# A change to a kernel

A Trainium2 kernel in Tile. Each change is traced through the code before it is run; then its result is given, and at the end why.

## The inputs

From the reference program:

~~~python
D_MODEL = 1024
BATCH = 1
SEQ = 256
DEPTH = 1
CHUNK = 64
Q_BLOCK = 128
FOX_HEAD_DIM = 128
N_FOX_HEADS = D_MODEL // FOX_HEAD_DIM
FOX_WIDTH = N_FOX_HEADS * FOX_HEAD_DIM
SGU_GROUP_DIM = 128
N_SGU_GROUPS = D_MODEL // SGU_GROUP_DIM
SGU_WIDTH = N_SGU_GROUPS * SGU_GROUP_DIM
SGU_LEN = 128
D_FF = 4 * D_MODEL
RMS_EPS = 1e-6
LN_EPS = 1e-5
COL_Q = 0
COL_K = COL_Q + FOX_WIDTH
COL_V = COL_K + FOX_WIDTH
COL_F = COL_V + FOX_WIDTH
COL_U = COL_F + N_FOX_HEADS
COL_SV = COL_U + SGU_WIDTH
COL_GA = COL_SV + SGU_WIDTH
COL_GB = COL_GA + D_MODEL
IN_WIDTH = COL_GB + D_MODEL
kernel_name = "fox_gmlp_gated_macaron_block"
_drawn_inputs = setup_inputs
def setup_inputs(seed: int = 0) -> dict:
    key = jax.random.key(seed)
    ks = jax.random.split(key, 24)
    L, D, F = DEPTH, D_MODEL, D_FF
    nrm = lambda k, shape, fan_in: jax.random.normal(k, shape, jnp.float32) * (fan_in ** -0.5)
    gain = lambda k, shape: 1.0 + 0.05 * jax.random.normal(k, shape, jnp.float32)
    return {
        "x": jax.random.normal(ks[0], (BATCH, SEQ, D), jnp.float32),
        "ffn1_pre_g": gain(ks[1], (L, D)),
        "ffn1_w_gate": nrm(ks[2], (L, D, F), D),
        "ffn1_w_up": nrm(ks[3], (L, D, F), D),
        "ffn1_w_down": nrm(ks[4], (L, F, D), F),
        "ffn1_post_g": gain(ks[5], (L, D)),
        "mix_pre_g": gain(ks[6], (L, D)),
        "w_in": nrm(ks[7], (L, D, IN_WIDTH), D),
        "b_forget": jax.random.uniform(ks[8], (L, N_FOX_HEADS), jnp.float32, 2.0, 6.0),
        "sgu_ln_g": gain(ks[9], (L, SGU_WIDTH)),
        "sgu_ln_b": 0.02 * jax.random.normal(ks[10], (L, SGU_WIDTH), jnp.float32),
        "sgu_w_s": nrm(ks[11], (L, N_SGU_GROUPS, SGU_LEN, SGU_LEN), SGU_LEN),
        "sgu_b_s": 1.0 + 0.02 * jax.random.normal(ks[12], (L, N_SGU_GROUPS, SGU_LEN), jnp.float32),
        "w_out": nrm(ks[13], (L, D, D), D),
        "mix_post_g": gain(ks[14], (L, D)),
        "ffn2_pre_g": gain(ks[15], (L, D)),
        "ffn2_w_gate": nrm(ks[16], (L, D, F), D),
        "ffn2_w_up": nrm(ks[17], (L, D, F), D),
        "ffn2_w_down": nrm(ks[18], (L, F, D), F),
        "ffn2_post_g": gain(ks[19], (L, D)),
    }
def setup_inputs(seed=0):
    import zlib
    import numpy as np
    out = dict(_drawn_inputs(seed))
    spreads = {}
    factors = {'sgu_ln_g': 2.715, 'sgu_ln_b': 6.899, 'sgu_b_s': 5.957, 'ffn2_post_g': 3.609}
    for name, (base, spread) in spreads.items():
        noise = np.random.default_rng([zlib.crc32(name.encode()), seed]).standard_normal(out[name].shape)
        drawn = base * np.exp(spread * noise) if base else spread * noise
        out[name] = __import__('jax').numpy.asarray(drawn.astype(out[name].dtype))
    for name, factor in factors.items():
        out[name] = (out[name] * factor).astype(out[name].dtype)
    return out
~~~

## The kernel

This version passes the check below. Lines that stand in the diff are not repeated here, as marked.

~~~python
from contextlib import ExitStack
import numpy as np
import concourse.bass as bass
import concourse.tile as tile
from concourse import mybir
from concourse._compat import with_exitstack
F32 = mybir.dt.float32
F32R = mybir.dt.float32r
AF = mybir.ActivationFunctionType
ALU = mybir.AluOpType
AX = mybir.AxisListType
PSUM = bass.MemoryType.PSUM
P = 128
D = 1024
T = 256
NT = T // P
FF = 4096
NF = FF // P
KT = D // P
H = 8
HD = 128
# ... lines 22 to 41 stand in the diff
        return psum.tile([P, 512], F32, tag="ps", name=name)
    def mid_tile(shape, name):
        return mid.tile(shape, F32, tag="m", name=name)
    x = const.tile([P, NT, D], F32, name="x")
    for t in range(NT):
        nc.sync.dma_start(out=x[:, t, :], in_=a["x"][t])
    xT = const.tile([P, KT, NT, 2, P], F32R, name="xT")
    ident = const.tile([P, P], F32, name="ident")
    power = const.tile([P, 4], F32, name="power")
    nc.vector.memset(power, -0.5)
    def gain(name, by=D):
        g = gains.tile([P, D], F32, tag="g", name=f"g_{name}")
        for c in range(0, D, by):
            nc.sync.dma_start(out=g[:, c:c + by], in_=a[name][:, c:c + by].broadcast_to([P, by]))
        return g
    def split(hi, lo, src):
        return [nc.scalar.copy(out=hi, in_=src),
                nc.vector.tensor_tensor(out=lo, in0=src, in1=hi.bitcast(F32), op=ALU.subtract)]
    def in_order(instructions):
        last = {}
        for i in instructions:
            if i.ins.engine in last:
                tc.add_manual_dep(i.ins, last[i.ins.engine], mybir.DependencyInfo(
                    mybir.DependencyClass.NoSync, mybir.DependencyReason.DATA), reason="in_order")
            last[i.ins.engine] = i.ins.name
    def load(src, name, parts=1):
        raw = raws.tile([P, 2048], F32, tag="raw", name=f"raw_{name}")
        for c in range(0, 2048, 2048 // parts):
# ... lines 70 to 89 stand in the diff
    def tick():
        now = [e for e in pending if e[0] <= 1]
        pending[:] = [e for e in pending if e[0] > 1]
        for e in pending:
            e[0] -= 1
        for e in now:
            e[1]()
    def square_sum(srcs, name, vector=None):
        ms = small.tile([P, 2], F32, tag="ms", name=f"ms_{name}")
        for c, src in enumerate(srcs):
            if vector is not None and c == 1:
                junk = mid_tile([P, 512], f"junk_{name}{c}")
                vector.append(nc.vector.scalar_tensor_tensor(out=junk, in0=src, scalar=1.0 / D, in1=src, op0=ALU.mult,
                                                             op1=ALU.mult, accum_out=ms[:, c:c + 1]))
                continue
            junk = small.tile([P, 512], mybir.dt.bfloat16, tag="junk", name=f"junk_{name}{c}", bufs=1)
            nc.scalar.activation(out=junk, in_=src, func=AF.Square, scale=1.0 / 32.0, accum_out=ms[:, c:c + 1])
        return ms
    def rstd(ms, name, trace=None):
        r = small.tile([P, 1], F32, tag="r", name=f"r_{name}")
        done = [nc.gpsimd.tensor_scalar(out=r, in0=ms[:, 0:1], scalar1=ms[:, 1:2], scalar2=RMS_EPS, op0=ALU.add,
                                        op1=ALU.add),
                nc.gpsimd.tensor_tensor(out=r, in0=r, in1=power[:, 0:1], op=ALU.pow)]
        if trace is not None:
            trace.extend(done)
        return r
    def halves(v):
        return [v[:, c * 512:(c + 1) * 512] for c in range(2)]
    def to_xT(t, c, src, name):
        ps = bank(f"tp_{name}{t}{c}")
        for i in range(4):
            nc.tensor.transpose(out=ps[:, i * P:(i + 1) * P], in_=src[:, i * P:(i + 1) * P], identity=ident)
        dst = xT[:, c * 4:c * 4 + 4, t]
        return split(dst[:, :, 0, :], dst[:, :, 1, :], ps.rearrange("p (k c) -> p k c", c=P))
    def normed(t, c, r, g, name):
        hn = mid_tile([P, 512], f"hn_{name}{t}{c}")
        return hn, nc.vector.scalar_tensor_tensor(out=hn, in0=halves(x[:, t])[c], scalar=r, in1=g[c], op0=ALU.mult,
                                                  op1=ALU.mult)
    def pre_norm(t, g, name):
        r = rstd(square_sum(halves(x[:, t]), f"{name}{t}"), f"{name}{t}")
        hs = [normed(t, c, r, halves(g), name)[0] for c in range(2)]
        def go():
            for c in range(2):
                to_xT(t, c, hs[c], name)
        return go
    def post_norm(t, ys, g, half, name):
        ms = square_sum(ys, f"{name}{t}")
        ygs = []
        for c in range(2):
            yg = mid_tile([P, 512], f"yg_{name}{t}{c}")
            nc.vector.scalar_tensor_tensor(out=yg, in0=ys[c], scalar=half, in1=halves(g)[c], op0=ALU.mult, op1=ALU.mult)
            ygs.append(yg)
        r = rstd(ms, f"{name}{t}")
        for xc, yg in zip(halves(x[:, t]), ygs):
            nc.vector.scalar_tensor_tensor(out=xc, in0=yg, scalar=r, in1=xc, op0=ALU.mult, op1=ALU.add)
    def wide(ps, lhs):
        top = ps.rearrange("p (t a c) -> p t a c", a=2, c=P)[:, :, 0, :]
        for k in range(KT):
            hi, lo = lhs(k)
            nc.tensor.matmul(ps, lhsT=hi, rhs=xT[:, k], start=k == 0, stop=False, skip_group_check=True)
            nc.tensor.matmul(top, lhsT=lo, rhs=xT[:, k, :, 0, :], start=False, stop=k == KT - 1, skip_group_check=True)
    def wide_sum(ps, name, scale=1.0):
        pv = ps.rearrange("p (t a c) -> p t a c", a=2, c=P)
        n = pv.shape[1]
        low = mid_tile([P, n, P], f"low_{name}")
        nc.scalar.activation(out=low, in_=pv[:, :, 1, :], func=AF.Copy, scale=scale)
        s = mid_tile([P, n, P], f"s_{name}")
        if scale == 1.0:
            nc.vector.tensor_tensor(out=s, in0=pv[:, :, 0, :], in1=low, op=ALU.add)
# ... lines 159 to 290 stand in the diff
        wf = small.tile([P, KT, H], F32, tag="wf", name="wf", bufs=1)
# ... lines 292 to 304 stand in the diff
            nc.vector.tensor_copy(out=idr[:, 1], in_=mask)
            nc.vector.tensor_tensor(out=pick, in0=ident[0:64, 0:H], in1=ident[0:64, 32:32 + H], op=ALU.add)
            nc.vector.tensor_copy(out=cs, in_=zero[0:64].unsqueeze(2).broadcast_to([64, 3, P]))
        later(FORGET, lambda: forget_gates(wfs, bf, zero, cs))
        return cs, idr, pick
    def forget_gates(wfs, bf, zero, cs):
        fps = bank("fps")
        for k in range(KT):
            nc.tensor.matmul(fps, lhsT=wfs[:, k, :], rhs=xT[:, k], start=k == 0, stop=k == KT - 1)
        fv = fps.rearrange("p (t a c) -> p t a c", t=NT, a=2)
        fl = mid_tile([H, NT, P], "fl")
        fa = mid_tile([H, NT, P], "fa")
        nc.scalar.activation(out=fa, in_=fv[0:H, :, 1], func=AF.Identity, bias=bf)
        nc.vector.tensor_tensor(out=fl, in0=fv[0:H, :, 0], in1=fa, op=ALU.add)
        for part in range(2):
            fa = mid_tile([H, NT, P], f"fa{part}")
            nc.scalar.copy(out=fa, in_=fv[32:32 + H, :, part])
            nc.vector.tensor_tensor(out=fl, in0=fl, in1=fa, op=ALU.add)
        fa = mid_tile([H, NT, P], "fabs")
        nc.vector.scalar_tensor_tensor(out=fa, in0=fl, scalar=-1.0, in1=fl, op0=ALU.mult, op1=ALU.max)
        nc.scalar.activation(out=fa, in_=fa, func=AF.Exp, scale=-1.0)
        nc.scalar.activation(out=fa, in_=fa, func=AF.Ln, bias=1.0)
        nc.vector.tensor_scalar(out=fl, in0=fl, scalar1=-1.0, scalar2=0.0, op0=ALU.mult, op1=ALU.max)
        nc.vector.tensor_tensor(out=fl, in0=fl, in1=fa, op=ALU.add)
        cc = mid_tile([H, NT, P], "cc")
        fl, cf = [v.rearrange("p t c -> p (t c)") for v in (fl, cc)]
        nc.vector.tensor_tensor_scan(out=cf, data0=fl, data1=zero[0:H].broadcast_to([H, NT * P]), initial=0.0,
                                     op0=ALU.add, op1=ALU.add)
        nc.scalar.copy(out=cs[0:H, 0:2], in_=cc)
        nc.vector.tensor_tensor(out=cs[32:32 + H, 0:2], in0=cc, in1=cs[0:H, 0:2].bitcast(F32), op=ALU.subtract)
# ... lines 335 to 349 stand in the diff
                tick()
        return oA
    def scores(h, qk, v, oA, cs, idr, pick):
        q, k = qk
        S = bank(f"S{h}")
        sts = [S[:, 0:128], S[:, 128:384]]
        nc.tensor.matmul(S[:, 0:384], lhsT=pick[:, h:h + 1].broadcast_to([64, P]), rhs=cs, start=True, stop=False,
                         skip_group_check=True)
        nc.tensor.matmul(S[:, 0:256], lhsT=idr[:, 0, :], rhs=idr[:, 1:2, :].broadcast_to([P, 2, P]), start=False,
                         stop=False, skip_group_check=True)
        nc.tensor.matmul(sts[0], lhsT=q[:, 0, :], rhs=k[:, 0, :], start=False, stop=True, skip_group_check=True)
        nc.tensor.matmul(S[:, 128:256], lhsT=q[:, 1, :], rhs=k[:, 1, :], start=False, stop=True, skip_group_check=True)
        nc.tensor.matmul(S[:, 256:384], lhsT=q[:, 1, :], rhs=k[:, 0, :], start=False, stop=True, skip_group_check=True)
        nmx = small.tile([P, NT], F32, tag="nmx", name=f"nmx{h}")
        sm = small.tile([P, NT], F32, tag="sm", name=f"sm{h}")
        pr = mid_tile([P, 384], f"p{h}")
        for t in range(NT):
            nc.vector.tensor_reduce(out=nmx[:, t:t + 1], in_=sts[t], axis=AX.X, op=ALU.max, negate=True)
            nc.scalar.activation(out=pr[:, t * P:t * P + (t + 1) * P], in_=sts[t], func=AF.Exp,
                                 bias=nmx[:, t:t + 1], accum_out=sm[:, t:t + 1])
        rs = small.tile([P, NT], F32, tag="rs", name=f"rs{h}")
        nc.vector.reciprocal(out=rs, in_=sm)
        hc = slice(h * P, (h + 1) * P)
        def turn():
            tp = bank(f"pT{h}")
            for j in range(3):
                js = slice(j * P, (j + 1) * P)
                nc.tensor.transpose(out=tp[:, js], in_=pr[:, js], identity=ident)
            pT = mid_tile([P, 3, P], f"pT{h}")
            nc.scalar.copy(out=pT, in_=tp[:, 0:384].rearrange("p (j c) -> p j c", c=P))
            later(1, lambda: values(pT))
        def values(pT):
            O = bank(f"O{h}")
            nc.tensor.matmul(O[:, 0:P], lhsT=pT[:, 0, :], rhs=v[:, 0, hc], start=True, stop=True, skip_group_check=True)
            nc.tensor.matmul(O[:, P:2 * P], lhsT=pT[:, 1, :], rhs=v[:, 1, hc], start=True, stop=False, skip_group_check=True)
            nc.tensor.matmul(O[:, P:2 * P], lhsT=pT[:, 2, :], rhs=v[:, 0, hc], start=False, stop=True, skip_group_check=True)
            for t in range(NT):
                nc.vector.tensor_scalar_mul(oA[:, t, hc], O[:, t * P:(t + 1) * P], rs[:, t:t + 1])
        later(TURN, turn)
    def mixer(turn_in):
        v = big.tile([P, NT, D], F32, tag="b", name="v")
        def v_done(t, c, ps):
# ... lines 392 to 400 stand in the diff
        bs = const.tile([P, H], F32, name="bs")
        nc.sync.dma_start(out=bs, in_=a["b_s"])
        lng, lnb = gain("sgu_ln_g"), gain("sgu_ln_b")
        vn = big.tile([P, NT, D], F32, tag="b", name="vn")
        def sv_done(t, c, ps):
            g = vn[:, t, c * 512:(c + 1) * 512]
            nc.scalar.activation(out=g, in_=ps, func=AF.Gelu)
            st = small.tile([P, 4, 6], F32, tag="st", name=f"st{t}{c}")
            mv = small.tile([P, 4, 2], F32, tag="mv", name=f"mv{t}{c}")
            for i in range(4):
                nc.vector.bn_stats(out=st[:, i, :], in_=g[:, i * P:(i + 1) * P])
                nc.vector.bn_aggr(out=mv[:, i, :], in_=st[:, i, :])
            rl = small.tile([P, 4], F32, tag="rl", name=f"rl{t}{c}")
            nc.vector.tensor_scalar_add(rl, mv[:, :, 1], LN_EPS)
            nc.gpsimd.tensor_tensor(out=rl, in0=rl, in1=power, op=ALU.pow)
            for i in range(4):
                gi = g[:, i * P:(i + 1) * P]
                cc = slice(c * 512 + i * P, c * 512 + (i + 1) * P)
                nc.vector.scalar_tensor_tensor(out=gi, in0=gi, scalar=mv[:, i, 0:1], in1=lng[:, cc],
# ... lines 420 to 426 stand in the diff
            def mix():
                mx = bank(f"mx{t}{c}")
                for i in range(4):
                    g = c * 4 + i
                    nc.tensor.matmul(mx[:, i * P:(i + 1) * P], lhsT=ws[:, g, :], rhs=vn[:, t, g * P:(g + 1) * P],
                                     start=True, stop=True)
                for i in range(4):
                    g = c * 4 + i
                    gc = slice(g * P, (g + 1) * P)
# ... lines 436 to 448 stand in the diff
                to_xT(t, c, ms[t, c], "m")
        def gb_done(t, c, ps):
            cs = slice(c * 512, (c + 1) * 512)
            sg = mid_tile([P, 512], f"sgb{t}{c}")
            nc.scalar.activation(out=sg, in_=ps, func=AF.Sigmoid)
            nc.vector.tensor_tensor(out=sg, in0=u[:, t, cs], in1=sg, op=ALU.mult)
            nc.vector.tensor_tensor(out=sg, in0=oA[:, t, cs], in1=sg, op=ALU.add)
# ... lines 456 to 462 stand in the diff
            ys[t, c] = ps
            if (t, c) == (0, 0):
                turn_m(1)
            if c == 1:
                post_norm(t, [ys[t, 0], ys[t, 1]], gp, 1.0, "pm")
# ... lines 468 to 474 stand in the diff
    warm = bank("warm")
    for _ in range(WARM):
# ... lines 477 to 483 stand in the diff
    hn = {}
    def norm_of(t, c):
        hn[t, c], i = normed(t, c, rs[t], g, "f1")
        trace.append(i)
# ... lines 488 to 503 stand in the diff
        if not gs:
# ... lines 505 to 526 stand in the diff
def kernel(**inputs):
    import concourse.bacc as bacc
    from concourse.bass_utils import run_bass_kernel_spmd
    i = {k: np.asarray(v) for k, v in inputs.items()}
    w = i["w_in"][0]
    d = D
    cols = {"q": 0, "k": d, "v": 2 * d, "f": 3 * d, "u": 3 * d + H, "sv": 4 * d + H, "ga": 5 * d + H, "gb": 6 * d + H}
    sec = {n: w[:, c:c + (H if n == "f" else d)] for n, c in cols.items()}
    mask = np.where(np.tril(np.ones((P, P), bool)), 0.0, -3e38).astype(np.float32)
    arrays = {
# ... lines 537 to 545 stand in the diff
        "w_o": _sec(i["w_out"][0]),
        "w_s": np.ascontiguousarray(i["sgu_w_s"][0].transpose(2, 0, 1)),
        "b_s": np.ascontiguousarray(i["sgu_b_s"][0].T),
        "b_forget": np.ascontiguousarray(i["b_forget"].reshape(H, 1)),
    }
    for n in ("v", "u", "sv", "ga", "gb"):
        arrays[f"w_{n}"] = _sec(sec[n])
    for n in ("ffn1_pre_g", "ffn1_post_g", "mix_pre_g", "mix_post_g", "ffn2_pre_g", "ffn2_post_g", "sgu_ln_g",
              "sgu_ln_b"):
        arrays[n] = np.ascontiguousarray(i[n].reshape(1, D))
    nc = bacc.Bacc("TRN2", target_bir_lowering=False, num_devices=1)
    feeds, aps = {}, {}
    for n, v in arrays.items():
        feeds[f"in_{n}"] = v
        aps[n] = nc.dram_tensor(f"in_{n}", v.shape, mybir.dt.from_np(v.dtype), kind="ExternalInput").ap()
    out = nc.dram_tensor("out_0", (NT, P, D), F32, kind="ExternalOutput").ap()
    with tile.TileContext(nc) as tc:
        block(tc, aps, out)
    r = run_bass_kernel_spmd(nc, [feeds], core_ids=[0])
    return r.results[0]["out_0"].reshape(1, T, D)
~~~

## The check

Each version is built for the chip and then run in the instruction-level simulator with its race detector on. The run must end, and the outputs must be finite and agree with the reference within bounds. A version can fail by a data race, a semaphore race, a deadlock, NaN or inf, wrong values, a read of memory that it has not written, or a refusal by the build. The simulator fills memory that was never written with NaN and refuses most reads of bytes that still belong to an earlier tile. Tile gives a tile its slot at its first write; tiles of one tag take their slots in the order in which the code first writes them, while other ready work may be reordered; a deadlock over slots is found when the kernel is built. The race detector takes semaphore waits and drains, with what follows from them, as order. Queue order serves between TensorE's matmuls and transposes, except in the row-tile case below; on another engine it does not order a compute instruction's write after an earlier compute instruction's read, whatever the distance. It also counts as data races, when nothing orders them, two engines on one PSUM bank and 32-partition quadrant, reads included; two matmuls from different row tiles of one tiling mode into one bank and quadrant; and two Pool instructions in which different Q7 cores both read or both write the same 16 partitions, the cores being counted from each operand's start partition. A wait on an engine's compute instruction covers its earlier compute instructions. Most reads of SBUF or PSUM bytes last written under another tensor's name are refused, padding included.

## Change 1, to the kernel above

~~~diff
--- before.py
+++ after.py
@@ -22,20 +22,25 @@
 RMS_EPS = 1e-6
 LN_EPS = 1e-5
 SCALE = 1.0 / float(np.sqrt(np.float32(HD)))
-DEFER = 10
+NB = 4
 KEEP = 2
-LEAD = 4
+HOLD = 2
 WARM = 14
 FORGET, SCORES, TURN = 5, 3, 3
+FAST1 = {(b, "u") for b in range(1, NB)}
+FAST2 = {(b, "u") for b in range(1, NB)}
+FASTM = set()
 @with_exitstack
 def block(ctx: ExitStack, tc: tile.TileContext, a: dict, out: bass.AP):
     nc = tc.nc
     const = ctx.enter_context(tc.tile_pool(name="const", bufs=1))
-    raws = ctx.enter_context(tc.tile_pool(name="raws", bufs=3))
-    wts = ctx.enter_context(tc.tile_pool(name="wts", bufs=11))
+    raws = ctx.enter_context(tc.tile_pool(name="raws", bufs=5))
+    wts = ctx.enter_context(tc.tile_pool(name="wts", bufs=4))
     gains = ctx.enter_context(tc.tile_pool(name="gains", bufs=2))
-    mid = ctx.enter_context(tc.tile_pool(name="mid", bufs=12))
+    mid = ctx.enter_context(tc.tile_pool(name="mid", bufs=11))
     big = ctx.enter_context(tc.tile_pool(name="big", bufs=3))
+    part = ctx.enter_context(tc.tile_pool(name="part", bufs=1))
+    aux = ctx.enter_context(tc.tile_pool(name="aux", bufs=1))
     small = ctx.enter_context(tc.tile_pool(name="small", bufs=4))
     psum = ctx.enter_context(tc.tile_pool(name="psum", bufs=8, space=PSUM))
     def bank(name):
@@ -70,20 +75,17 @@
             cs = slice(c, c + 2048 // parts)
             nc.sync.dma_start(out=raw[:, cs], in_=src[:, cs])
         return raw
-    def piece(raw, j, name, trace=None):
-        r = raw[:, j * 1024:(j + 1) * 1024]
-        hi = wts.tile([P, 1024], F32R, tag="hi", name=f"hi_{name}_{j}")
-        lo = wts.tile([P, 1024], F32R, tag="lo", name=f"lo_{name}_{j}")
-        done = split(hi, lo, r)
-        if trace is not None:
-            trace.extend(done)
+    def parts_of(raw, name, parts=1, trace=None):
+        hi = wts.tile([P, 2048], F32R, tag="hi", name=f"hi_{name}")
+        lo = wts.tile([P, 2048], F32R, tag="lo", name=f"lo_{name}")
+        for c in range(0, 2048, 2048 // parts):
+            cs = slice(c, c + 2048 // parts)
+            done = split(hi[:, cs], lo[:, cs], raw[:, cs])
+            if trace is not None:
+                trace.append(done)
         return hi, lo
-    def unit(src, name):
-        raw = load(src, name)
-        return [piece(raw, j, name) for j in range(2)]
-    def view(piece, **kw):
-        (k, n), = kw.items()
-        return [w.rearrange("p (k n) -> p k n", k=n) for w in piece]
+    def quarter(src, name):
+        return parts_of(load(src, name), name)
     pending = []
     def later(n, fn):
         pending.append([n, fn])
@@ -159,132 +161,189 @@
         else:
             nc.vector.scalar_tensor_tensor(out=s, in0=pv[:, :, 0, :], scalar=scale, in1=low, op0=ALU.mult, op1=ALU.add)
         return s
+    def proj(ps, t, w, kh, i, n):
+        for k in range(i * 4 // n, (i + 1) * 4 // n):
+            hi, lo = [v[:, k * 512:(k + 1) * 512] for v in w]
+            for q, (xs, v) in enumerate(((0, hi), (0, lo), (1, hi))):
+                nc.tensor.matmul(ps, lhsT=xT[:, kh * 4 + k, t, xs, :], rhs=v, start=kh == 0 and k == 0 and q == 0,
+                                 stop=kh == 1 and k == 3 and q == 2)
+    def section(src, name, done):
+        for c in range(2):
+            pss = [None, None]
+            for kh in range(2):
+                w = quarter(src[c, kh], f"{name}{c}{kh}")
+                for i in range(2):
+                    for t in range(NT):
+                        if pss[t] is None:
+                            pss[t] = bank(f"{name}{t}{c}")
+                        proj(pss[t], t, w, kh, i, 2)
+                    if kh == 1 and i == 1:
+                        for t in range(NT):
+                            done(t, c, pss[t])
+                    yield
+    def section_by_tile(src, name, done, first=None):
+        ws = {}
+        for t in range(NT):
+            for c in range(2):
+                for kh in range(2):
+                    if (c, kh) not in ws:
+                        ws[c, kh] = first if first and (c, kh) == (0, 0) else quarter(src[c, kh], f"{name}{c}{kh}")
+                ps = bank(f"{name}{t}{c}")
+                for kh in range(2):
+                    proj(ps, t, ws[c, kh], kh, 0, 1)
+                    if kh == 1:
+                        done(t, c, ps)
+                    yield
+    def sums(name):
+        kept = big.tile([P, NT, 2, 512], F32, tag="b", name=f"kept_{name}")
+        for t in range(NT):
+            for c in range(2):
+                hi, lo = [xT[:, c * 4:c * 4 + 4, t, i, :].bitcast(F32) for i in range(2)]
+                nc.vector.tensor_tensor(out=kept[:, t, c].rearrange("p (k c) -> p k c", c=P), in0=hi, in1=lo, op=ALU.add)
+        a11, a12, a21, a22 = [kept[:, i, j] for i in range(2) for j in range(2)]
+        parts = part.tile([P, 4, 4, 2, P], F32R, tag="p", name=f"parts_{name}")
+        v = []
+        for i, (p, q, op) in enumerate(((a21, a22, ALU.subtract), (0, a11, ALU.subtract), (a11, a21, ALU.subtract),
+                                        (a12, 1, ALU.add))):
+            p, q = [v[z] if isinstance(z, int) else z for z in (p, q)]
+            v.append(mid_tile([P, 512], f"sum_{name}{i}"))
+            nc.vector.tensor_tensor(out=v[i], in0=p, in1=q, op=op)
+            split(parts[:, i, :, 0, :], parts[:, i, :, 1, :], v[i].rearrange("p (k c) -> p k c", c=P))
+        return parts
+    def fast(src, name, parts, done):
+        b11, b12, b22, b21 = [load(src[c, kh], f"{name}{c}{kh}") for c, kh in ((0, 0), (1, 0), (1, 1), (0, 1))]
+        def lhs_x(kh, t):
+            return lambda k, xs: xT[:, kh * 4 + k, t, xs, :]
+        def lhs_s(i):
+            return lambda k, xs: parts[:, i, k, xs, :]
+        def product(ps, lhs, raw, nm, start):
+            w = parts_of(raw, f"{name}{nm}")
+            for k in range(4):
+                hi, lo = [z[:, k * 512:(k + 1) * 512] for z in w]
+                for q, (xs, z) in enumerate(((0, hi), (0, lo), (1, hi))):
+                    nc.tensor.matmul(ps, lhsT=lhs(k, xs), rhs=z, start=start and k == 0 and q == 0,
+                                     stop=k == 3 and q == 2, skip_group_check=True)
+        def add(out, p, q):
+            nc.vector.tensor_tensor(out=out, in0=p, in1=q, op=ALU.add)
+        def mixed(nm, p, q, op):
+            o = mid_tile([P, 512], f"{name}{nm}")
+            nc.vector.tensor_tensor(out=o, in0=p, in1=q, op=op)
+            return o
+        a = bank(f"{name}A")
+        product(a, lhs_x(0, 0), b11, "p1", True)
+        p1 = mid_tile([P, 512], f"{name}p1")
+        nc.scalar.copy(out=p1, in_=a)
+        yield
+        add(b11, b11, b12)
+        t2 = raws.tile([P, 2048], F32, tag="raw", name=f"raw_{name}t2")
+        add(t2, b11, b22)
+        b = bank(f"{name}B")
+        product(b, lhs_s(1), t2, "p6", True)
+        u2 = mixed("u2", b, p1, ALU.add)
+        yield
+        product(a, lhs_x(1, 0), b21, "p2", False)
+        done(0, 0, a)
+        yield
+        c = bank(f"{name}C")
+        product(c, lhs_s(0), b11, "p5", True)
+        w = mixed("w", c, u2, ALU.subtract)
+        yield
+        add(b12, b12, b22)
+        d = bank(f"{name}D")
+        product(d, lhs_s(2), b12, "p7", True)
+        done(1, 1, mixed("y11", w, d, ALU.subtract))
+        yield
+        product(c, lhs_s(3), b22, "p3", False)
+        done(0, 1, mixed("y01", c, u2, ALU.subtract))
+        yield
+        add(t2, t2, b21)
+        product(d, lhs_x(1, 1), t2, "p4", False)
+        done(1, 0, mixed("y10", d, u2, ALU.add))
+        yield
     marks = {}
-    def swiglu(gate, up, hT, name):
-        g = wide_sum(gate, f"g{name}")
-        sg = mid_tile([P, NT, P], f"sg{name}")
-        nc.scalar.activation(out=sg, in_=g, func=AF.Silu)
-        u = wide_sum(up, f"u{name}")
-        nc.vector.tensor_tensor(out=u, in0=sg, in1=u, op=ALU.mult)
-        return split(hT[:, :, 0, :], hT[:, :, 1, :], u)[1]
-    def ffn(n, lead, done, turned=None):
-        gu, dn = a[f"gu{n}"], a[f"dn{n}"]
-        hTs, ys, downs = {}, {}, {}
-        def hT_of(f):
-            if f not in hTs:
-                hT4 = big.tile([P, 4, NT, 2, P], F32R, tag="b", name=f"hT{n}_{f}")
-                for i in range(4):
-                    hTs[f + i] = (hT4[:, i], hT4)
-            return hTs[f]
-        def gate_up(f, pieces):
-            pss = [bank(f"g{n}_{f}"), bank(f"u{n}_{f}")]
-            for m in range(2):
-                def lhs(k):
-                    return [w[:, k % 4, m * P:(m + 1) * P] for w in view(pieces[k // 4], k=4)]
-                wide(pss[m], lhs)
-            marks[n, f] = swiglu(pss[0], pss[1], hT_of(f)[0], f"{n}_{f}")
-        def gate_up_of(f, pieces, t, between):
-            nm = f"{n}_{f}_{t}"
-            ps = bank(f"gu{nm}")
-            for i in range(2):
-                if i == 1 and between:
-                    between()
-                for k in range(KT):
-                    hi, lo = [w[:, k % 4, :] for w in view(pieces[f + i][k // 4], k=4)]
-                    for q, (xs, w) in enumerate(((0, hi), (0, lo), (1, hi))):
-                        nc.tensor.matmul(ps[:, i * 256:(i + 1) * 256], lhsT=xT[:, k, t, xs, :], rhs=w,
-                                         start=k == 0 and q == 0, stop=k == KT - 1 and q == 2, skip_group_check=True)
-            pv = ps.rearrange("p (i m c) -> p i m c", i=2, m=2)
-            sg = mid_tile([P, 2, P], f"sg{nm}")
-            nc.scalar.activation(out=sg, in_=pv[:, :, 0], func=AF.Silu)
-            nc.vector.tensor_tensor(out=sg, in0=pv[:, :, 1], in1=sg, op=ALU.mult)
-            def turn():
-                hp = bank(f"hp{nm}")
-                for i in range(2):
-                    nc.tensor.transpose(out=hp[:, i * P:(i + 1) * P], in_=sg[:, i], identity=ident)
-                h2 = hT_of(f)[1][:, f % 4:f % 4 + 2, t]
-                split(h2[:, :, 0, :], h2[:, :, 1, :], hp[:, 0:256].rearrange("p (i c) -> p i c", i=2))
-            return turn
+    def ffn(n, quick, done, before=None, after=None, first=None):
+        gs, us, dn = a[f"g{n}"], a[f"u{n}"], a[f"dn{n}"]
+        hTs, ys, downs, sgs = {}, {}, {}, {}
         def down(f, t, cs=(0, 1)):
             if f not in downs:
-                downs[f], downs[f + 1] = unit(dn[f // 2], f"d{n}_{f}")
+                w = quarter(dn[f // 2], f"d{n}_{f}")
+                for i in range(2):
+                    downs[f + i] = [v[:, i * 1024:(i + 1) * 1024] for v in w]
             if t not in ys:
                 ys[t] = [bank(f"y{n}_{t}{c}") for c in range(2)]
             hi, lo = downs[f]
-            hT = hTs[f][0]
             for q, (xs, w) in enumerate(((0, hi), (0, lo), (1, hi))):
                 for c in cs:
-                    nc.tensor.matmul(ys[t][c], lhsT=hT[:, t, xs, :], rhs=w[:, c * 512:(c + 1) * 512],
+                    nc.tensor.matmul(ys[t][c], lhsT=hTs[f // 4][:, f % 4, t, xs, :], rhs=w[:, c * 512:(c + 1) * 512],
                                      start=f == 0 and q == 0, stop=f == NF - 1 and q == 2)
-        if lead:
-            pieces = [None] * lead
-            turns = []
-            for t in range(NT):
-                for f in range(0, lead, 2):
-                    if t == 0:
-                        for i in range(2):
-                            pieces[f + i] = unit(gu[f + i], f"g{n}_{f + i}")
-                    turns.append(gate_up_of(f, pieces, t, (t, f) == (0, lead - 2) and (lambda: turned(1))))
-                    if len(turns) > 1:
-                        turns[-2]()
-        late = []
-        nxt = 0
-        for f in range(lead, NF):
-            gate_up(f, first if (n, f) == (1, 0) else unit(gu[f], f"g{n}_{f}"))
-            if f == lead and lead:
-                turns[-1]()
-            while nxt < f:
-                down(nxt, 0)
-                if nxt < NF - DEFER:
-                    down(nxt, 1)
+        def gate_done(b):
+            def go(t, c, y):
+                sg = mid_tile([P, 512], f"sg{n}_{b}{t}{c}")
+                nc.scalar.activation(out=sg, in_=y, func=AF.Silu)
+                sgs[t, c] = sg
+            return go
+        def up_done(b):
+            def go(t, c, y):
+                h = sgs[t, c]
+                nc.vector.tensor_tensor(out=h, in0=y, in1=h, op=ALU.mult)
+                def turn():
+                    f4 = 2 * b + c
+                    if f4 not in hTs:
+                        hTs[f4] = big.tile([P, 4, NT, 2, P], F32R, tag="b", name=f"hT{n}_{f4}")
+                    ps = bank(f"hp{n}_{b}{t}{c}")
+                    for i in range(4):
+                        nc.tensor.transpose(out=ps[:, i * P:(i + 1) * P], in_=h[:, i * P:(i + 1) * P], identity=ident)
+                    marks[n, f4] = split(hTs[f4][:, :, t, 0, :], hTs[f4][:, :, t, 1, :],
+                                         ps.rearrange("p (i c) -> p i c", c=P))[1]
+                later(2, turn)
+            return go
+        side, parts = [], []
+        for b in range(NB):
+            steps = []
+            for src, kind, fn in ((gs[b], "g", gate_done(b)), (us[b], "u", up_done(b))):
+                nm = f"{kind}{n}_{b}"
+                if (b, kind) == (0, "g"):
+                    steps.append((section_by_tile(src, nm, fn, first), 8))
+                elif (b, kind) in quick:
+                    steps.append((fast(src, nm, parts[0], fn), 7))
                 else:
-                    late.append(nxt)
-                nxt += 1
-        late.append(NF - 1)
-        down(late[0], 1)
-        down(late[1], 1)
-        down(NF - 1, 0)
+                    steps.append((section(src, nm, fn), 8))
+            total = sum(k for _, k in steps)
+            keep = HOLD if b == NB - 1 else 0
+            had, gone, at = len(side) - keep, 0, 0
+            for gen, _ in steps:
+                for _ in gen:
+                    at += 1
+                    if b == 0 and at == 2 and before:
+                        before()
+                    if b == 0 and at == 9 and quick:
+                        parts.append(sums(f"f{n}"))
+                    tick()
+                    while had > 0 and gone < had * at // total:
+                        f = side.pop(0)
+                        down(f, 0)
+                        down(f, 1)
+                        gone += 1
+            side += range(8 * b, 8 * b + 8)
+        for f in side[:HOLD]:
+            down(f, 0)
+            down(f, 1)
+            tick()
+        late = side[HOLD:]
+        for f in late:
+            down(f, 0)
         done(0, ys[0])
-        for e in late[2:-KEEP]:
-            down(e, 1)
-        if n == 1:
-            turned(0)
+        for f in late[:-KEEP]:
+            down(f, 1)
+        if after:
+            after()
         for c in range(2):
-            for e in late[-KEEP:]:
-                down(e, 1, (c,))
+            for f in late[-KEEP:]:
+                down(f, 1, (c,))
         done(1, ys[1])
-    def proj(ps, t, pieces, ks):
-        for k in ks:
-            hi, lo = [w[:, k % 2, :] for w in view(pieces[k // 2], k=2)]
-            for q, (xs, w) in enumerate(((0, hi), (0, lo), (1, hi))):
-                nc.tensor.matmul(ps, lhsT=xT[:, k, t, xs, :], rhs=w, start=k == 0 and q == 0,
-                                 stop=k == KT - 1 and q == 2)
-    def chunk(src, name, c):
-        return unit(src[c, 0], f"{name}{c}a") + unit(src[c, 1], f"{name}{c}b")
-    def section(src, name, done):
-        for c in range(2):
-            pieces = chunk(src, name, c)
-            pss = [bank(f"{name}{t}{c}") for t in range(NT)]
-            for j in range(4):
-                for t in range(NT):
-                    proj(pss[t], t, pieces, (2 * j, 2 * j + 1))
-                if j < 3:
-                    tick()
-            for t in range(NT):
-                done(t, c, pss[t])
+    def run(gen):
+        for _ in gen:
             tick()
-    def section_by_tile(src, name, done):
-        chunks = {}
-        for t in range(NT):
-            for c in range(2):
-                if c not in chunks:
-                    chunks[c] = chunk(src, name, c)
-                ps = bank(f"{name}{t}{c}")
-                proj(ps, t, chunks[c], range(0, 4))
-                tick()
-                proj(ps, t, chunks[c], range(4, 8))
-                done(t, c, ps)
-                tick()
     def forget():
         mask = const.tile([P, P], F32, name="mask")
         nc.sync.dma_start(out=mask, in_=a["mask"])
@@ -292,13 +351,13 @@
         nc.sync.dma_start(out=wf, in_=a["w_f"])
         bf = small.tile([H, 1], F32, tag="bf", name="bf", bufs=1)
         nc.sync.dma_start(out=bf, in_=a["b_forget"])
-        wfs = wts.tile([P, KT, P], F32R, tag="hi", name="wfs")
+        wfs = aux.tile([P, KT, P], F32R, tag="aux", name="wfs")
         idr = const.tile([P, 2, P], F32R, name="idr")
         zero = const.tile([P, 1], F32, name="zero")
         pick = const.tile([2 * 32, H], F32R, name="pick")
         cs = small.tile([64, 3, P], F32R, tag="cs", name="cs", bufs=1)
         nc.vector.memset(zero, 0.0)
-        with tc.issue_after(marks[1, 24].ins):
+        with tc.issue_after(marks[1, 6].ins):
             nc.vector.tensor_copy(out=wfs, in_=zero.unsqueeze(2).broadcast_to([P, KT, P]))
             split(wfs[:, :, 0:H], wfs[:, :, 32:32 + H], wf)
             nc.vector.tensor_copy(out=idr[:, 0], in_=ident)
@@ -335,15 +394,13 @@
         nc.vector.tensor_copy(out=cs[:, 2], in_=cs[:, 0].bitcast(F32))
     def attention(v, cs, idr, pick):
         oA = big.tile([P, NT, D], F32, tag="b", name="oA")
-        pieces = []
         for h in range(H):
-            if h % 2 == 0:
-                pieces = unit(a["w_qk"][h // 2, 0], f"qk{h}a") + unit(a["w_qk"][h // 2, 1], f"qk{h}b")
+            w = quarter(a["w_qk"][h // 2, h % 2], f"qk{h}")
             qk = []
             for m in range(2):
                 ps = bank(f"qk{h}{m}")
-                hl = view(pieces[2 * (h % 2) + m], k=KT)
-                wide(ps, lambda k: [w[:, k, :] for w in hl])
+                hl = [z[:, m * 1024:(m + 1) * 1024].rearrange("p (k n) -> p k n", k=KT) for z in w]
+                wide(ps, lambda k: [z[:, k, :] for z in hl])
                 qk.append(wide_sum(ps, f"qk{h}{m}", SCALE if m == 0 else 1.0))
                 if m == 1:
                     later(SCORES, lambda h=h, qk=qk: scores(h, qk, v, oA, cs, idr, pick))
@@ -392,9 +449,12 @@
             nc.scalar.copy(out=v[:, t, c * 512:(c + 1) * 512], in_=ps)
         later(3, turn_in[1])
         kept = forget()
-        section_by_tile(a["w_v"], "v", v_done)
+        run(section_by_tile(a["w_v"], "v", v_done))
+        parts = sums("mx") if FASTM else None
+        def columns(src, name, done):
+            run(fast(src, name, parts, done) if name in FASTM else section(src, name, done))
         oA = attention(v, *kept)
-        ws = raws.tile([P, H, P], F32, tag="raw", name="ws")
+        ws = aux.tile([P, H, P], F32, tag="aux", name="ws")
         nc.vector.memset(ws[64:128, :, 0:64], 0.0)
         nc.sync.dma_start(out=ws[0:64], in_=a["w_s"][0:64])
         nc.sync.dma_start(out=ws[64:128, :, 64:128], in_=a["w_s"][64:128, :, 64:128])
@@ -420,7 +480,7 @@
                                                op0=ALU.subtract, op1=ALU.mult)
                 nc.vector.scalar_tensor_tensor(out=gi, in0=gi, scalar=rl[:, i:i + 1], in1=lnb[:, cc],
                                                op0=ALU.mult, op1=ALU.add)
-        section(a["w_sv"], "sv", sv_done)
+        columns(a["w_sv"], "sv", sv_done)
         u = big.tile([P, NT, D], F32, tag="b", name="u")
         def u_done(t, c, ps):
             nc.scalar.activation(out=u[:, t, c * 512:(c + 1) * 512], in_=ps, func=AF.Gelu)
@@ -436,13 +496,13 @@
                     nc.vector.scalar_tensor_tensor(out=u[:, t, gc], in0=mx[:, i * P:(i + 1) * P], scalar=bs[:, g:g + 1],
                                                    in1=u[:, t, gc], op0=ALU.add, op1=ALU.mult)
             later(2 + t, mix)
-        section(a["w_u"], "u", u_done)
+        columns(a["w_u"], "u", u_done)
         def ga_done(t, c, ps):
             oc = oA[:, t, c * 512:(c + 1) * 512]
             sg = mid_tile([P, 512], f"sga{t}{c}")
             nc.scalar.activation(out=sg, in_=ps, func=AF.Sigmoid)
             nc.vector.tensor_tensor(out=oc, in0=oc, in1=sg, op=ALU.mult)
-        section(a["w_ga"], "ga", ga_done)
+        columns(a["w_ga"], "ga", ga_done)
         ms = {}
         def turn_m(t):
             for c in range(2):
@@ -456,7 +516,7 @@
             ms[t, c] = sg
             if (t, c) == (1, 0):
                 turn_m(0)
-        section_by_tile(a["w_gb"], "gb", gb_done)
+        run(section_by_tile(a["w_gb"], "gb", gb_done))
         gp, gn = gain("mix_post_g"), gain("ffn2_pre_g")
         ys, turn = {}, {}
         def wo_done(t, c, ps):
@@ -468,7 +528,7 @@
                 turn[t] = pre_norm(t, gn, "f2")
                 if t == 0:
                     later(4, turn[0])
-        section_by_tile(a["w_o"], "wo", wo_done)
+        run(section_by_tile(a["w_o"], "wo", wo_done))
         return turn
     idle = const.tile([P, 512], mybir.dt.bfloat16, name="idle")
     nc.vector.memset(idle, 0.0)
@@ -477,7 +537,7 @@
         nc.tensor.matmul(warm, lhsT=idle[:, 0:P], rhs=idle, start=True, stop=True)
     g = halves(gain("ffn1_pre_g", 512))
     nc.sync.dma_start(out=ident, in_=a["ident"])
-    trace, rs, first = [], [], []
+    trace, rs = [], []
     for t in range(NT):
         ms = square_sum(halves(x[:, t]), f"f1{t}", vector=trace)
         rs.append(rstd(ms, f"f1{t}", trace))
@@ -488,16 +548,18 @@
     def turn_of(t, c):
         trace.extend(to_xT(t, c, hn[t, c], "f1"))
     norm_of(0, 0)
+    norm_of(0, 1)
     norm_of(1, 0)
-    norm_of(0, 1)
     norm_of(1, 1)
+    raw = load(a["g1"][0][0, 0], "g1_0", 2)
+    splits = []
     turn_of(0, 0)
+    first = parts_of(raw, "g1_0", 2, splits)
+    trace.extend(splits[0])
+    turn_of(0, 1)
+    trace.extend(splits[1])
     turn_of(1, 0)
-    raw = load(a["gu1"][0], "g1_0", 2)
-    first.append(piece(raw, 0, "g1_0", trace))
-    turn_of(0, 1)
     turn_of(1, 1)
-    first.append(piece(raw, 1, "g1_0", trace))
     in_order(trace)
     turn, gs = {}, []
     def done1(t, y):
@@ -505,22 +567,21 @@
             gs.extend([gain("ffn1_post_g"), gain("mix_pre_g")])
         post_norm(t, y, gs[0], 0.5, "p1")
         turn[t] = pre_norm(t, gs[1], "mx")
-    ffn(1, 0, done1, lambda t: turn[t]())
+    ffn(1, FAST1, done1, after=lambda: turn[0](), first=first)
     turn = mixer(turn)
     gp2 = gain("ffn2_post_g")
     def done2(t, y):
         post_norm(t, y, gp2, 0.5, "p2")
         for c in range(2):
             nc.sync.dma_start(out=out[t, :, c * 512:(c + 1) * 512], in_=x[:, t, c * 512:(c + 1) * 512])
-    ffn(2, LEAD, done2, lambda t: turn[t]())
-def _gu(gate, up):
-    w = np.stack([gate, up]).reshape(2, KT, P, NF, P)
-    return np.ascontiguousarray(w.transpose(3, 2, 1, 0, 4)).reshape(NF, P, 2048)
+    ffn(2, FAST2, done2, before=lambda: turn[1]())
 def _dn(w):
     return np.ascontiguousarray(w.reshape(NF // 2, 2, P, D).transpose(0, 2, 1, 3)).reshape(NF // 2, P, 2048)
 def _sec(w):
     w = w.reshape(2, 4, P, 2, 512)
     return np.ascontiguousarray(w.transpose(3, 0, 2, 1, 4)).reshape(2, 2, P, 2048)
+def _blocks(w):
+    return np.stack([_sec(w[:, b * 1024:(b + 1) * 1024]) for b in range(NB)])
 def _qk(q, k):
     w = np.stack([q, k]).reshape(2, KT, P, H, HD)
     return np.ascontiguousarray(w.transpose(3, 2, 0, 1, 4)).reshape(H // 2, 2, P, 2048)
@@ -537,9 +598,11 @@
         "x": np.ascontiguousarray(i["x"].reshape(NT, P, D)),
         "ident": np.eye(P, dtype=np.float32),
         "mask": mask,
-        "gu1": _gu(i["ffn1_w_gate"][0], i["ffn1_w_up"][0]),
+        "g1": _blocks(i["ffn1_w_gate"][0]),
+        "u1": _blocks(i["ffn1_w_up"][0]),
         "dn1": _dn(i["ffn1_w_down"][0]),
-        "gu2": _gu(i["ffn2_w_gate"][0], i["ffn2_w_up"][0]),
+        "g2": _blocks(i["ffn2_w_gate"][0]),
+        "u2": _blocks(i["ffn2_w_up"][0]),
         "dn2": _dn(i["ffn2_w_down"][0]),
         "w_qk": _qk(sec["q"], sec["k"]),
         "w_f": np.ascontiguousarray(sec["f"].reshape(KT, P, H).transpose(1, 0, 2)),
~~~

### Trace

1. Hunks in the diff's order.
 - Constants: `DEFER` and `LEAD` go; `NB`, `HOLD`, `FAST1`, `FAST2`, `FASTM` come.
 - Pools: `raws` 3 to 5, `wts` 11 to 4, `mid` 12 to 11; new `part` and `aux` with one buffer each.
 - `piece`/`unit`/`view` become `parts_of`/`quarter`, with 2048-wide `hi` and `lo`.
 - `proj`, `section`, `section_by_tile` are rewritten, the last two as generators. `sums` and `fast` are new: a 2x2 block product with 7 multiplications, banks A to D, tags `raw`, `hi`, `lo`, `m`, `b`, `p`.
 - `ffn` is rewritten with four column blocks, transposes through `later(2, turn)`, and `down` calls spread over the steps.
 - `wfs` and `ws` move to `aux`; `marks[1, 24]` becomes `marks[1, 6]`.
 - `attention` takes one quarter per head; `mixer` runs the generators.
 - The head splits `g1` early; the host adds `_blocks`.

2. Marks: `marks[n, f4]` is written for f4 0 to 7. `turn` for f4 = 6 runs in block 3, before `forget()` in `mixer`. The key exists.

3. Is the seven-product algebra right? `kept[:, t, c]` holds A with t as row block and c as contraction half. Sums: v0 = A21-A22, v1 = v0-A11 taken as p=v[0], q=a11, v2 = A11-A21, v3 = A12+v[1] = A12+A21-A22-A11. Weights: b11 = B11, b12 = `src[1,0]` = B12, b22 = B22, b21 = `src[0,1]` = B21. Write s = A21-A22-A11 and T = B11+B12+B22.
 - p1 = A11B11, p6 = sT, u2 = p6+p1.
 - y00 = p1+A12B21, correct.
 - c = (A21-A22)(B11+B12), w = c-u2, y11 = w-(A11-A21)(B12+B22). The B11 terms are A21-A22-s-A11 = 0. The B12 terms are A21-A22-s-A11+A21 = A21. The B22 terms are -s-A11+A21 = A22. Correct.
 - y01 = c+(A12+s)B22-u2. B11: A21-A22-s-A11 = 0. B12: A21-A22-s = A11. B22: A12+s-s = A12. Correct.
 - y10 = d+A22(T+B21)+u2. B11: A22+s+A11 = A21. B12: A11-A21+A22+s = 0. B22: the same, 0. B21: A22. Correct.

4. PSUM bits: `product(a, ..., "p2", False)` adds onto bank A after p1 was copied out by ScalarE. The bits are left set by p1's matmuls, and A is one live tile, so p2 accumulates as intended. Tile tracks the write after the ScalarE read. C and D are used the same way.

5. The `b` slots (3): in block 1, the `down` quota at step 8 is 8*8//15 = 4, so f 0 to 3 are queued before hT2's first turn at about step 12, and hT0 is freed before hT3. In block 3 the quota is 6*10//15 = 4, again before hT6's first turn. The last turn is queued at step 15 and runs at the first tick of `side[:HOLD]`, before f = 24 in `late`. No trouble here.

6. Space. The pools grew by more than 5 KiB, so the total is formed in bytes per partition.
 - `raws`: 5 * 8192 = 40960. `wts`: 2 tags * 4 * 8192 = 65536. `gains`: 8192. `mid`: 11 * 2048 = 22528. `big`: 3 * 8192 = 24576. `part`: 4*4*2*128*4 = 16384. `aux`: 4096. Together 182272.
 - `const`: x 8192, xT 16384, ident 512, mask 512, idr 1024, idle 1024, and power, zero, pick, bs at 32 each after padding: 27776.
 - `small`: junk 1024, wf 256, bf 32, cs 1536, st 4*96 = 384, mv 128, and ms, r, nmx, sm, rs, rl at 128 each = 768: 4128.
 - Total 214176. Without any padding, `const` is 27732 and `small` 3540, total 213544.
 The Trainium skill, on SBUF size, gives 224 KiB active less 16 KiB of descriptor scratch, about 208 KiB = 212992. The total is over by 1184 bytes, and by 552 with no padding. All pools are open together through `ctx.enter_context`, and each tag keeps its `bufs` slots.

7. Does the previous version agree with this count? Its pools were 24576 + 90112 + 8192 + 24576 + 24576 = 172032; with the same `const` and `small` that makes 203936, under 212992. The change adds 10240. The count agrees with a passing predecessor. Left-out lines could only add tiles.

8. Raw slots inside `fast`, in case the space were to fit. Block 1 has 15 steps. At step 10, the second of `fast`, live raws are b11, b12, b22, b21 and `t2`: all five. b11's last reader is the split for p5 (step 4), b12's is p7's, b22's is p3's, b21's and t2's come at step 7. After the tick at step 10 the quota is 80//15 = 5, so `down(4, 0)` runs `quarter(dn[2], ...)`, the sixth `raw` tile. Its DMA needs b11 to be freed.

9. Can p5's split go ahead? It first-writes a `hi` tile, and tiles of tag `hi` are first written in code order: p6, d1_4, p2, p5. The `hi` of d1_4 reads the unloaded raw. So d1_4's split waits for its raw, the raw waits for p5's split, and p5's split waits behind d1_4's. That is a cycle over slots, a second fault.

10. `aux` with one slot: `wfs` is read by `forget_gates` at `later(FORGET, ...)`, well inside the 8 steps of `section_by_tile` for v, and `ws` is written later. That order is sound.

11. Ranking. Two faults stand: SBUF exceeds the usable size by about 1 KiB, and a slot cycle in `fast`. Both are certain from the printed lines if the limit is 208 KiB. The pools must be placed before slots are handed out, so the space refusal should be met first; if the real limit is slightly larger, the build would report the deadlock instead. The forecast is a refusal for lack of space.

Verdict before the run: the build refuses it (chance of passing: 4 in 100).

### Result

The version was refused by the build.

~~~text
ValueError: Not enough space for pool "small" with 4.03125 kb per partition, max_allocated=0 in MemoryType.SB. There was 2.71875 kb per partition left
  Pool allocated at kernel.py:44
  line 626, in kernel: block(tc, aps, out)
~~~

## Trying a fix

Step 6 found this: its 4128 bytes for `small` are the message's 4.03125 kb, against 2.71875 kb left, so 1.3125 kb is missing. `wfs` and `ws` can share `part`'s slot, which frees `aux`'s 4 kb. Step 9's hidden cycle is cured by loading `b21` at p2.

~~~diff
--- before.py
+++ after.py
@@ -41,5 +41,4 @@
     big = ctx.enter_context(tc.tile_pool(name="big", bufs=3))
     part = ctx.enter_context(tc.tile_pool(name="part", bufs=1))
-    aux = ctx.enter_context(tc.tile_pool(name="aux", bufs=1))
     small = ctx.enter_context(tc.tile_pool(name="small", bufs=4))
     psum = ctx.enter_context(tc.tile_pool(name="psum", bufs=8, space=PSUM))
@@ -212,5 +211,5 @@
         return parts
     def fast(src, name, parts, done):
-        b11, b12, b22, b21 = [load(src[c, kh], f"{name}{c}{kh}") for c, kh in ((0, 0), (1, 0), (1, 1), (0, 1))]
+        b11, b12, b22 = [load(src[c, kh], f"{name}{c}{kh}") for c, kh in ((0, 0), (1, 0), (1, 1))]
         def lhs_x(kh, t):
             return lambda k, xs: xT[:, kh * 4 + k, t, xs, :]
@@ -242,4 +241,5 @@
         u2 = mixed("u2", b, p1, ALU.add)
         yield
+        b21 = load(src[0, 1], f"{name}01")
         product(a, lhs_x(1, 0), b21, "p2", False)
         done(0, 0, a)
@@ -352,5 +352,5 @@
         bf = small.tile([H, 1], F32, tag="bf", name="bf", bufs=1)
         nc.sync.dma_start(out=bf, in_=a["b_forget"])
-        wfs = aux.tile([P, KT, P], F32R, tag="aux", name="wfs")
+        wfs = part.tile([P, KT, P], F32R, tag="p", name="wfs")
         idr = const.tile([P, 2, P], F32R, name="idr")
         zero = const.tile([P, 1], F32, name="zero")
@@ -455,5 +455,5 @@
             run(fast(src, name, parts, done) if name in FASTM else section(src, name, done))
         oA = attention(v, *kept)
-        ws = aux.tile([P, H, P], F32, tag="aux", name="ws")
+        ws = part.tile([P, H, P], F32, tag="p", name="ws")
         nc.vector.memset(ws[64:128, :, 0:64], 0.0)
         nc.sync.dma_start(out=ws[0:64], in_=a["w_s"][0:64])
~~~

Dropping `aux` leaves 6.71875 kb for the 4.03125 kb of `small`. The slot of `p` passes from `parts_f1` to `wfs`, `ws` and `parts_f2`, each after the last use before it. At step 10 `b11`, `b12`, `b22`, `t2` and d1_4 fill five raw slots; `b21` follows when d1_4 is split, which no longer needs p5. Left-out lines, an uncounted slot cycle or the tolerance of the seven-product form remain the risks. Chance of passing: 80 in 100.

The patched version passed the check.

The pass confirms that the pools fit and no slot cycle remains; it was not run on a chip. The space cure gives up real bytes. As no run tested the `b21` hunk alone, its need is not proven. `b21`'s early load is given up, and `wfs`, `ws` and `parts_f2` now wait for the single `p` slot. A non-empty `FASTM` would have to be traced anew: `ws` would wait for `parts_mx`, which is still to be read.

## Why change 1 failed

The deciding rule, by the message, is that every pool open at once must fit. The Trainium skill's SBUF size table puts the usable space at about 208 KiB. Before the change the other pools took 10240 bytes less, and that margin protected these lines.

The second rule, not shown by a run, is that a tile whose first write waits for a release, directly or through its source, must not stand in its tag's first-write order ahead of a tile that must be written before that release can come.

On a chip. The build refuses this version, so no program exists and nothing reaches a chip.

The trace in hindsight. The forecast was right, and step 6 decided it.

Step 6 has a false figure: "The total is over by 1184 bytes". The message gives 4128 - 2784 = 1344. The missing 160 bytes are in no line counted there.

The result settles the padding doubt: `small` is counted padded, 4128 and not 3540.

Step 2 is inexact in placing the turn for f4 = 6 in block 3. Only its first turn runs there; the second, whose mark replaces the first's, runs at the first tick of `side[:HOLD]`, still before `forget()`.

Steps 8 and 9 name a slot cycle that was not run. It holds on recount: five raws live, quota 80//15 = 5, and `d1_4` ahead of p5 in tag `hi`. The patched version lacks it. Its `b21` is loaded only after `d1_4`, so `d1_4` finds a fifth raw slot free, and `b21` waits at most for a release that does not need p5.

To carry over. When a change trades buffer counts between pools and adds new ones, sum every pool in padded bytes against the usable SBUF size. Then, for a tag with few slots, count the tiles held live across each `yield` at which other code may ask for the same tag.
